# A change to a kernel

A Trainium2 kernel in raw Bass. Each change is traced through the code before it is run; then its result is given, and at the end why.

## The inputs

From the reference program:

~~~python
D_MODEL = 1024
BATCH = 1
SEQ = 256
DEPTH = 1
CHUNK = 64
N_HEADS_A = 4
HEAD_DIM_A = 64
WIDTH_A = N_HEADS_A * 2 * HEAD_DIM_A
Q_BLOCK = 128
N_HEADS_B = 8
HEAD_DIM_B = 64
WIDTH_B = N_HEADS_B * HEAD_DIM_B
N_PREV_CHUNKS = 8
REL_CLIP = 128
IN_COLS = 3 * WIDTH_A + 3 * WIDTH_B + 2 * D_MODEL
N_EXPERTS = 32
TOP_K = 4
D_FF = 1024
SWIGLU_ALPHA = 1.702
SWIGLU_LIMIT = 7.0
EXPERT_BLOCK = 128
DEEPNORM_ALPHA = (2 * DEPTH) ** 0.25
DEEPNORM_BETA = (8 * DEPTH) ** -0.25
LN_EPS = 1e-5
DEPTH_2 = 2
CONV_DIM = D_MODEL // 2
CONV_WIDTH = 3
HG_HEADS = 4
HG_DK = 128
HG_DV = (D_MODEL // 2) // HG_HEADS
HG_FDIM = HG_HEADS * HG_DK
HG_WIDTH = HG_HEADS * HG_DV
SB_HEADS = 16
SB_HEAD_DIM = D_MODEL // SB_HEADS
SB_WIDTH = SB_HEADS * SB_HEAD_DIM
D_FF_2 = 4 * D_MODEL
N_EVEN = (DEPTH_2 + 1) // 2
N_ODD = DEPTH_2 // 2
AB_IN = 3 * CONV_DIM + 2 * HG_FDIM + 2 * HG_WIDTH
AB_MIX = CONV_DIM + HG_WIDTH
EPS = 1e-6
_drawn_inputs = setup_inputs
def setup_inputs(seed=0):
    out = dict(first_inputs(seed))
    for name, value in second_inputs(seed + 1).items():
        if name != "x":
            out[name + "_2"] = value
    return out
def setup_inputs(seed=0):
    import zlib
    import numpy as np
    out = dict(_drawn_inputs(seed))
    spreads = {}
    factors = {'b_gate': 8.0,
     'lambda_q1': 24.707,
     'lambda_k1': 3.845,
     'lambda_q2': 4.682,
     'lambda_k2': 6.963,
     'subln_w': 5.234,
     'rel_bias': 8.0,
     'w_branch_b': 2.9,
     'b_router': 8.0,
     'b_exp_in': 8.0,
     'b_exp_out': 8.0,
     'norm_mix_2': 4.687,
     'norm_mlp_2': 23.16,
     'hg_norm_2': 64.0,
     'lb_logits_2': 7.597,
     'q_norm_2': 200.0,
     'k_norm_2': 200.0,
     'w_qkv_2': 8.0,
     'w_out_c_2': 8.0}
    for name, (base, spread) in spreads.items():
        noise = np.random.default_rng([zlib.crc32(name.encode()), seed]).standard_normal(out[name].shape)
        drawn = base * np.exp(spread * noise) if base else spread * noise
        out[name] = __import__('jax').numpy.asarray(drawn.astype(out[name].dtype))
    for name, factor in factors.items():
        out[name] = (out[name] * factor).astype(out[name].dtype)
    return out
~~~

## The kernel

This version passes the check below. Parts that the changes do not touch are left out, as marked.

~~~python
import math
from contextlib import ExitStack
import concourse.bass as bass
import concourse.mybir as mybir
F32 = mybir.dt.float32
F32R = mybir.dt.float32r
I32 = mybir.dt.int32
ALU = mybir.AluOpType
ACT = mybir.ActivationFunctionType
AX = mybir.AxisListType.X
ds = bass.ds
P = 128
D = 1024
S = 256
TT = S // P
KT = D // P
COLS = 512
CK = 4
RING = 4
AHEAD = 2
LOADED = AHEAD + RING
# ... lines 22 to 26 left out
HA, DA = 4, 64
HB = 8
# ... lines 29 to 32 left out
E = 32
TOPK = 4
# ... lines 35 to 38 left out
        self.nc, self.ctx, self.dram = nc, ctx, dram
        self.chunk = 0
        self.chain = 0
        self.parts = 0
    def sb(self, name, shape, dt=F32, ctx=None):
        return (ctx or self.ctx).enter_context(self.nc.sbuf_tensor(name, shape, dt))
    def sem(self, name):
        return self.ctx.enter_context(self.nc.semaphore(name))
# ... lines 47 to 83 left out
def make(nc, ctx, dram):
# ... lines 85 to 88 left out
        c.xth = c.sb("xth", [P, KT, S], F32R, ctx=early)
        c.xtl = c.sb("xtl", [P, KT, S], F32R, ctx=early)
# ... lines 91 to 97 left out
    c.psum = ctx.enter_context(nc.psum_tensor("banks", [P, 8, COLS], F32))
    c.bank = [c.psum[:, b, :] for b in range(8)]
    c.arrived = [c.sem(f"arrived{s}") for s in range(RING)]
    c.high_ready = c.sem("high_ready")
    c.low_ready = c.sem("low_ready")
# ... lines 103 to 109 left out
    c.silu = c.sb("silu_c", [P, KT, PANELS - 1 + GROUP])
    c.fold = c.sb("fold", [P, GROUP])
    c.summed = c.sem("mod_summed")
    c.folded = c.sem("mod_folded")
    c.mod_rows = nc.dram_tensor("mod_rows", [2 * PANELS, COLS], F32).ap()
# ... lines 115 to 122 left out
def load_chunk(c, sp, n, slot, src, whole=False):
    if not isinstance(n, int) or n >= RING:
        sp.wait_ge(c.used if whole else c.low_ready, n - RING + 1)
    sp.dma_start(c.raw[:, slot], src).then_inc(c.arrived[slot], 16)
# ... lines 127 to 138 left out
def split_low_half(c, dve, n, h, done):
    rows = slice(h * CK // 2, (h + 1) * CK // 2)
# ... lines 141 to 143 left out
def multiply_by_tiles(c, pe, n, k0, first_banks, last_banks, xh=None, xl=None):
    xh, xl = xh or c.xth, xl or c.xtl
    for m in range(TT):
        toks = slice(m * P, m * P + P)
        for chunk, banks in ((n, first_banks), (n + 1, last_banks)):
            pe.wait_ge(c.low_ready, chunk + 1)
            for k in range(CK):
                for j, (x, w) in enumerate(((xh, c.wh), (xh, c.wl), (xl, c.wh))):
                    mm = pe.matmul(banks[m][:, :], x[:, k0 + k, toks], w[:, chunk % RING, k], start=False,
                                   stop=k == CK - 1 and j == 2, skip_group_check=True)
            mm.then_inc(c.tile_used if m == 0 else c.used, 1)
def multiply_rows(c, pe, n, slot, k0, banks, first, last, xh=None, xl=None, long=False, turn=None,
# ... lines 156 to 158 left out
    for k in ks:
        if turn is not None and k % 2 == 0:
            pe.wait_ge(c.xl_ready, turn + (k0 + k) // 2 + 1)
        for m in range(len(banks)):
            toks = slice(m * P, m * P + P)
            for j, (x, w) in enumerate(((xh, c.wh), (xh, c.wl), (xl, c.wh))):
                mm = pe.matmul(banks[m][:, :], x[:, k0 + k, toks], w[:, slot, k],
                               start=first and k == 0 and j == 0, stop=last and k == CK - 1 and j == 2,
                               skip_group_check=long)
    if ks[-1] == CK - 1:
        mm.then_inc(c.used, 1)
def multiply_tile(c, pe, n, slot, k0, bank, m, first, done=None, last=True, turn=None):
    pe.wait_ge(c.low_ready, n + 1)
    toks = slice(m * P, m * P + P)
    for k in range(CK):
        if turn is not None and k % 2 == 0:
            pe.wait_ge(c.xl_ready, turn + FOR_ROWS.index((m, (k0 + k) // 2)) + 1)
        for j, (x, w) in enumerate(((c.xth, c.wh), (c.xth, c.wl), (c.xtl, c.wh))):
            mm = pe.matmul(bank[:, :], x[:, k0 + k, toks], w[:, slot, k], start=first and k == 0 and j == 0,
# ... lines 178 to 180 left out
def multiply_cols(c, pe, n, slot, k0, banks, first, last, xh=None, xl=None, turn=None, ready=(1, 2, 3, 4), half=None):
    xh, xl = xh or c.xth, xl or c.xtl
    pe.wait_ge(half or c.low_ready, 1 if half else n + 1)
    for k in range(CK):
# ... lines 185 to 188 left out
        for b in range(COLS // P):
            out = banks[b // 2][:, (b % 2) * S:(b % 2) * S + S]
            cols = slice(b * P, b * P + P)
            for j, (w, x) in enumerate(((c.wh, xh), (c.wh, xl), (c.wl, xh))):
                mm = pe.matmul(out, w[:, slot, k, cols], x[:, k0 + k, :],
# ... lines 194 to 196 left out
def linked(c, dve, ins):
    c.chain += 1
    ins.then_inc(c.vec_step, 1)
    dve.wait_ge(c.vec_step, c.chain)
# ... lines 201 to 205 left out
def layer_norm_dve(c, dve, v, x, gain, shift):
# ... lines 207 to 215 left out
    for m in range(TT):
        last = dve.scalar_tensor_tensor(x[:, m], x[:, m], c.mv[:, m, 0:1], gain, ALU.subtract, ALU.mult)
    linked(c, dve, last)
    dve.wait_ge(c.rs_ready, v + 1)
    for m in range(TT):
        last = dve.scalar_tensor_tensor(x[:, m], x[:, m], c.rs[:, m:m + 1], shift, ALU.mult, ALU.add)
    linked(c, dve, last)
def turn_pe(c, pe, v, x, banks, kt=KT):
# ... lines 224 to 229 left out
def turn_columns_pe(c, pe, x, at, banks, kt=4):
# ... lines 231 to 236 left out
def turn_act(c, act, v, banks, kt=KT, at=0):
# ... lines 238 to 241 left out
def turn_dve(c, dve, v, banks, kt=KT, at=0):
    for b in range(kt // 2):
        dve.wait_ge(c.xh_ready, v + b + 1)
        part = slice(at + 2 * b, at + 2 * b + 2)
        dve.tensor_tensor(c.xtl[:, part, :], banks[b][:, :].rearrange("p (k s) -> p k s", k=2),
                          c.xth[:, part, :].bitcast(F32), ALU.subtract).then_inc(c.xl_ready, 1)
def turned_all(c, pe, v, kt=KT):
    pe.wait_ge(c.xl_ready, v + kt // 2)
PANEL = 2
PANELS = 6 * D // COLS
GIVEN = 8
GIVEN_IN = (0, 0, 0, 0, 1, 1, 2, 1, 2, 1)
class ModPart:
    def __init__(self, c, layer, first, count, bank, rows, sums, name):
        self.layer, self.first, self.count, self.bank = layer, first, count, bank
        self.chunks = PANEL * count
        self.W = c.chunk
        c.parts += 1
        self.stored = 16 * c.parts
        self.number = c.parts
        self.sums = sums
        self.rows = rows
        self.loaded = c.sem(name + "bias_loaded")
        self.done = c.sem(name + "done")
        self.early = 0
        self.given = 0
    def number_of(self, j):
        return self.W + j - self.early
def ada_source(c, layer, j):
    return rows_cols(c.dram["ada_w_2"][layer], j % 2 * 512, j // 2 * COLS)
GROUP = 32
def mod_chunk(c, pe, part, j):
    if j >= part.chunks:
        return
    n = part.number_of(j)
    pe.wait_ge(c.arrived[n % RING], (n // RING + 1) * 16)
    mod_product(c, pe, part, j, c.raw[:, n % RING]).then_inc(c.used, 1)
def keep_busy(c, pe, bank, count):
    for _ in range(count):
        pe.matmul(bank[:, 0:P], c.ident[:, :], c.ident[:, :], start=True, stop=True, skip_group_check=True)
def mod_product(c, pe, part, j, rows):
    p, h = j // PANEL, j % PANEL
    for k in range(CK):
        mm = pe.matmul(c.bank[part.bank][k * GROUP:k * GROUP + GROUP, :],
# ... lines 286 to 289 left out
def mod_sums_dve(c, dve, part):
    dve.wait_ge(c.used, part.W + part.chunks - part.early)
    dve.tensor_copy(part.sums, c.bank[part.bank]).then_inc(c.summed, 1)
def mod_fold_pe(c, pe, part):
    pe.wait_ge(c.summed, part.number)
    pe.matmul(c.bank[part.bank][0:GROUP, :], c.fold[:, :], part.sums, start=True, stop=True
              ).then_inc(c.folded, 1)
def mod_passed(c, eng, split_ready, part):
    eng.wait_ge(c.used, part.W + part.chunks - part.early)
    eng.sem_inc(split_ready, part.chunks - part.early)
def mod_bias_load(c, act, part):
    lo = part.first * COLS
    act.dma_start(part.rows, c.dram["ada_b_2"][part.layer, lo:lo + part.count * COLS].rearrange(
        "(j n) -> j n", n=COLS)).then_inc(part.loaded, 16)
def mod_bias_dve(c, dve, part):
    dve.wait_ge(c.folded, part.number)
    dve.wait_ge(part.loaded, 16)
    dve.tensor_tensor(part.rows, c.bank[part.bank][0:part.count, :], part.rows, ALU.add).then_inc(part.done, 1)
def mod_turn_pe(c, pe, part, n):
    pe.wait_ge(part.done, 1)
# ... lines 310 to 320 left out
def mod_store_act(c, act, part):
    act.wait_ge(part.done, 1)
    row = part.layer * PANELS + part.first
    act.dma_start(c.mod_rows[row:row + part.count, :], part.rows).then_inc(c.mod_stored, 16)
# ... lines 325 to 329 left out
def phase_in(c):
    nc, d = c.nc, c.dram
    W = c.chunk
    panels = 10
    after = panels * 2
# ... lines 335 to 338 left out
    c.subln = c.sb("subln", [P, 128], ctx=c.mix)
    c.lam = c.sb("lam", [P, 4], ctx=c.mix)
# ... lines 341 to 347 stand in the diff
    x_loaded = [c.sem(f"x_loaded{m}") for m in range(TT)]
    bias_loaded = c.sem("bias_loaded")
# ... lines 350 to 358 left out
    cols_turned = c.sem("in_cols_turned")
    evacuated = c.sem("in_evacuated")
# ... lines 361 to 369 stand in the diff
        return sum(GIVEN_IN[0:p + 1])
    with ExitStack() as local, nc.Block() as block:
# ... lines 372 to 384 left out
        def _(sp):
# ... lines 386 to 408 left out
            for n in range(LOADED, after + RING):
                if n % 2 == 0 and n // 2 - 2 < panels:
                    p = n // 2 - 2
                    for i in range(given_last(p - 1), given_last(p)):
# ... lines 413 to 416 left out
                        else:
                            sp.wait_ge(c.given_taken, i - 1)
                        sp.dma_start(given_rows[i % 2][:, :, :], ada_source(c, 0, i)).then_inc(given_loaded[i % 2], 16)
# ... lines 420 to 424 left out
        def _(pool):
# ... lines 426 to 430 left out
            def done(ins):
# ... lines 432 to 435 left out
            pool.memset(c.silu[:, :, :], 0.0).then_inc(silu_zero, 1)
            pool.memset(selector, 0.0).then_inc(silu_zero, 1)
# ... lines 438 to 501 left out
        def _(dve):
# ... lines 503 to 531 left out
            def given_chunk(i):
# ... lines 533 to 540 left out
                for k in range(CK):
                    scale = c.silu[:, h * CK + k, PANELS - 1:PANELS]
# ... lines 543 to 550 left out
            for p in range(panels):
# ... lines 552 to 580 left out
                for b in range(2):
# ... lines 582 to 588 left out
                    else:
                        g = slice((p - 6) * COLS, (p - 5) * COLS)
                        last = dve.tensor_tensor(c.gates[:, b, g], banks[b][:, :], c.gates[:, TT - 1, g], ALU.add)
# ... lines 592 to 623 left out
ATTENDED = 2 * HA + HB
def load_first(c, sp, n):
    layer, e, which = first_chunks()[n]
# ... lines 627 to 631 left out
    units = ATTENDED
# ... lines 633 to 636 left out
    weighed = c.unit_weighed = c.sem("weighed")
# ... lines 638 to 640 left out
    kept = c.unit_kept = c.sem("kept")
# ... lines 642 to 646 left out
    block = c.block
# ... lines 648 to 654 left out
        total = c.sb("total", [P, 2, 2], ctx=local)
# ... lines 656 to 659 left out
        part = c.first_part = ModPart(c, 0, 0, FIRST_MOD, 7, c.acts[0:FIRST_MOD, :, :].rearrange("p k s -> p (k s)"), a[:, 0].rearrange("p j s -> p (j s)"), "mod0a_")
        part.early = part.given = GIVEN
        W, after = part.W, part.chunks - GIVEN
        @block.sync
        def _(sp):
            wa, wb = d["w_branch_a"][0], d["w_branch_b"][0]
            for n in range(RING, after):
                load_chunk(c, sp, W + n, n % RING, ada_source(c, 0, GIVEN + n), True)
            for n in range(after, after + 4):
                load_chunk(c, sp, W + n, n % RING, rows_cols((wb, wa)[(n - after) // 2], 0, n % 2 * COLS), True)
            sp.wait_ge(maxed, units)
            load_first(c, sp, 1)
            for n in range(after + 4, after + LOADED):
                load_chunk(c, sp, W + n, n % RING, rows_cols(d["w_out"][0], 0, n % 2 * COLS))
                if n == after + 4:
                    sp.wait_ge(kept, units)
                    load_first(c, sp, 0)
            for j, name in enumerate(("ln1_g", "ln1_b")):
                sp.dma_start(norm[:, j, :], d[name][0].partition_broadcast(P)).then_inc(c.ln_loaded, 16)
# ... lines 679 to 855 left out
    c.place = c.sb("place", [P, TT, PASSES, E], ctx=c.moe)
    c.place_of = c.place[:, :, :, :].rearrange("p m b e -> p m (b e)")
def phase_merge(c):
    nc, d = c.nc, c.dram
    W = c.chunk
    after = 8
# ... lines 862 to 876 left out
    block = c.block
    half_used = c.sem("half_used")
    first = c.first_part
    with ExitStack() as local:
# ... lines 881 to 887 left out
        before = c.sb("before", [P, P], ctx=local)
        ones = c.sb("ones", [P, P], ctx=local)
        number = c.sb("number", [P, E], ctx=local)
# ... lines 891 to 894 left out
        gate = c.sb("gate", [P, TT, TOPK], ctx=local)
# ... lines 896 to 901 left out
        def _(sp):
            for n in range(LOADED, after):
                load_chunk(c, sp, W + n, n % RING, rows_cols(w_out, 512, n % 2 * COLS))
            sp.wait_ge(c.mod_stored, first.stored)
            sp.wait_ge(c.mod_turned, 1)
            sp.wait_ge(merged, 4)
            load_first(c, sp, 2)
            for j in range(2):
                sp.wait_ge(c.low_ready, W + after - RING + 2 * j + 2)
                load_first(c, sp, 7 + j)
            for j in range(2):
                sp.wait_ge(c.used, W + after - RING + 2 * j + 2)
                load_first(c, sp, 3 + 2 * j)
                load_first(c, sp, 4 + 2 * j)
            load_first(c, sp, 9)
        @block.gpsimd
        def _(pool):
            pool.wait_ge(c.folded, 1)
            pool.memset(ones[:, :], 1.0).then_inc(tri_step, 1)
            pool.wait_ge(tri_step, 1)
            pool.affine_select(out=before[:, :], in_=ones[:, :], compare_op=ALU.is_gt, fill=0.0, base=0,
                               pattern=[[1, P]], channel_multiplier=-1).then_inc(tri_step, 1)
            pool.wait_ge(tri_step, 2)
            pool.iota(number[:, :], pattern=[[1, E]], base=0, channel_multiplier=0,
                      allow_small_or_imprecise_dtypes=True).then_inc(tri_step, 1)
            pool.iota(c.slot_number[:, :], pattern=[[0, 2], [1, CAP]], base=1, channel_multiplier=0,
                      allow_small_or_imprecise_dtypes=True).then_inc(tri_step, 1)
# ... lines 929 to 1046 left out
        def weights_dve(dve):
# ... lines 1048 to 1052 left out
            for m in range(TT):
                last = dve.tensor_tensor(hit[:, m], hit[:, m], gate[:, m].unsqueeze(2).to_broadcast([P, TOPK, E]),
# ... lines 1055 to 1131 left out
HALF = 64
# ... lines 1133 to 1141 left out
        def sem(signal):
            return c.sem("item_" + signal)
# ... lines 1144 to 1147 left out
        self.weighed = sem("weighed")
# ... lines 1149 to 1176 left out
        bank = c.bank[hid_banks(c, par) + g]
# ... lines 1178 to 1290 left out
def order_of(more, later=True):
# ... lines 1292 to 1300 left out
def phase_experts(c):
    nc, d = c.nc, c.dram
    W = c.chunk
# ... lines 1304 to 1311 left out
    c.weighed = c.sb("weighed", [P, TT, SLOTS], ctx=c.exp)
# ... lines 1313 to 1334 left out
    block = c.block
# ... lines 1336 to 1340 left out
    with ExitStack() as local:
# ... lines 1342 to 1427 left out
        def _(pe):
# ... lines 1429 to 1446 left out
            for m, h, rows in groups:
                pe.matmul(c.bank[2 * m + h], weight_t[rows], bias_out[rows], start=True, stop=False,
                          skip_group_check=True)
# ... lines 1450 to 1493 left out
def spill_bodies(c):
# ... lines 1495 to 1498 left out
    def items(eng, name, body):
        count = eng.alloc_register("spill_seq_" + name)
# ... lines 1501 to 1580 left out
def make_second(c):
    c.gate = c.sb("gate_rows", [P, 2, D], ctx=c.two)
    c.diag = c.sb("diag", [P, TT, P], ctx=c.two)
    c.ht = c.sb("ht", [P, KT, S], ctx=c.two)
    c.gain_cols = c.sb("gain_cols", [P, KT], ctx=c.two)
# ... lines 1586 to 1591 stand in the diff
    c.tile_used = c.sem("tile_used")
    c.tiles = 0
# ... lines 1594 to 1600 left out
def norm_apply_dve(c, dve, v, m, source, gain, shift):
    linked(c, dve, dve.scalar_tensor_tensor(c.x[:, m].rearrange("p (h n) -> p h n", h=2), source, c.mv[:, m, 0:1],
                                            gain.rearrange("p (h n) -> p h n", h=2), ALU.subtract, ALU.mult))
# ... lines 1604 to 1617 left out
    dve.tensor_scalar(c.diag[:, m, :], c.ident[:, :], c.rs[:, m:m + 1], None, ALU.mult).then_inc(c.h_ready, 1)
SCAN_MOD = 4
# ... lines 1620 to 1627 stand in the diff
    for name, count in SECOND:
        if k < count:
# ... lines 1630 to 1636 stand in the diff
                return rows_cols(c.dram[name][0], k % 2 * 512, AB_ORDER[k // 2] * COLS)
            if name in ("out_c_first", "out_c_last"):
                return rows_cols(c.dram["w_out_c_2"][0], 0 if name == "out_c_first" else 512, k * COLS)
            if name == "w_out_ab_2":
                return rows_cols(c.dram[name][0], k // 2 * 512, k % 2 * COLS)
            return rows_cols(c.dram[name][0], k % 2 * 512, k // 2 * COLS)
        k -= count
def taken_whole(c, n):
    k = n - c.second
    for name, count in SECOND:
        if k < count:
# ... lines 1648 to 1654 left out
def load_static(c, sp, first, end):
    for n in range(c.chunk + first, c.chunk + end):
        load_chunk(c, sp, n, n % RING, static_source(c, n), taken_whole(c, n - RING))
# ... lines 1658 to 1680 left out
def chunks(t):
    flat = t.rearrange("p h s -> p (h s)") if len(t.shape) == 3 else t
    return flat.rearrange("p (h c s) -> p h c s", h=HG, c=CH)
def bounds_first_dve(c, dve):
    linked(c, dve, dve.tensor_tensor(c.tail[:, :], c.lb_in[:, 0], c.lb_in[:, 1], ALU.max))
    linked(c, dve, dve.tensor_tensor(c.tail[:, :], c.tail[:, :], c.lb_in[:, 2], ALU.max))
    dve.tensor_tensor(c.lb[:, :, :], c.lb_in[:, :, :], c.tail[:, :].unsqueeze(1).to_broadcast([P, 3, HG]),
                      ALU.subtract).then_inc(c.lb_step, 1)
# ... lines 1689 to 1729 left out
def phase_project_ab(c):
    nc, d = c.nc, c.dram
    W = c.chunk
# ... lines 1733 to 1741 left out
    panels = 7
# ... lines 1743 to 1767 left out
    mod_rows = c.sb("mod1a_rows", [SCAN_MOD, COLS], ctx=cm)
    part = c.scan_part = ModPart(c, 1, 0, SCAN_MOD, 7, mod_rows[:, :], c.kk[1][:, 0:2].rearrange("p h s -> p (h s)"),
                                 "mod1a_")
    part.early = BEFORE
    part.W = c.chunk + 2 * panels
# ... lines 1773 to 1777 left out
    block = c.block
    if True:
        @block.sync
        def _(sp):
            for n in range(BEFORE):
                if n % 2 == 0:
                    sp.wait_ge(ring.used, free(EXPERT_SLOTS - 5 + n // 2))
                sp.dma_start(gap[:, n], ada_source(c, 1, n)).then_inc(gap_loaded[n // 2], 16)
                if n == 0:
                    for j, name in enumerate(("ln2_g", "ln2_b")):
                        sp.dma_start(c.ln2[:, j, :], d[name][0].partition_broadcast(P)).then_inc(c.ln2_loaded, 16)
            for n in range(RING):
                if n % 2 == 0:
                    sp.wait_ge(ring.used, free(EXPERT_SLOTS - 1 - RING // 2 + n // 2))
                load_chunk(c, sp, W + n, (W + n) % RING, static_source(c, W + n))
            spill_sp(sp)
            sp.wait_ge(c.moe_summed, 2)
            sp.wait_ge(c.mod_stored, c.first_part.stored)
            gate_load(c, sp, 0)
            load_static(c, sp, RING, 2 * panels + RING)
        @block.gpsimd
        def _(pool):
            pool.wait_ge(c.moe_summed, 2)
            steps = 0
            def done(x):
# ... lines 1803 to 1876 left out
        def _(dve):
# ... lines 1878 to 1902 left out
            for p in range(panels):
# ... lines 1904 to 1924 left out
                for b in range(2):
# ... lines 1926 to 1930 left out
                    elif p == 2:
                        last = dve.tensor_tensor(c.ac[:, tiles, :], wide, c.ac[:, tiles, :], ALU.mult)
# ... lines 1933 to 1936 left out
                    else:
                        last = dve.tensor_tensor(outs[p][:, b, :], bank, outs[p][:, b, :], ALU.mult)
                last.then_inc(evacuated, 1)
                if p == 2:
# ... lines 1941 to 1945 left out
                    for back in (1, 2):
                        for k in range(4):
                            last = dve.scalar_tensor_tensor(c.ya[:, k, back:S], c.ac[:, k, 0:S - back],
# ... lines 1949 to 1974 left out
def phase_recur(c):
    nc, d = c.nc, c.dram
    W = c.chunk + PANEL * SCAN_MOD - BEFORE
    levels = len(WIDTHS)
    masked = c.sem("masked")
    summed = c.sem("summed")
# ... lines 1981 to 1983 left out
    block = c.block
    with ExitStack() as local:
        qq, kk, key = c.qq, c.kk, c.key
        kk0, kk1 = kk
        part = c.scan_part
        sq = c.sb("hsq", [P, TT, HG], ctx=local)
        @block.sync
        def _(sp):
            load_static(c, sp, RING, part.chunks - BEFORE + 4 + LOADED)
            sp.wait_ge(c.mod_stored, part.stored)
        @block.gpsimd
        def _(pool):
            for l in range(3, levels - 1):
                span_dve(c, pool, l)
        @block.scalar
        def _(act):
# ... lines 2000 to 2014 left out
            for h in range(HG):
                act.wait_ge(c.turned, 24 + h // 2 + 1)
                x = act.activation(c.xth[:, 4 + h, :], c.bank[4 + h // 2][:, h % 2 * S:h % 2 * S + S], ACT.Copy,
                                   scale=c.hnorm[:, h:h + 1])
# ... lines 2019 to 2025 left out
        def _(dve):
# ... lines 2027 to 2064 left out
            for m in range(TT):
                for h in range(HG):
                    head = slice(h * P, h * P + P)
                    last = dve.scalar_tensor_tensor(c.v[:, m, head], c.bank[4 + m][:, head], sq[:, m, h:h + 1],
# ... lines 2069 to 2087 left out
        def _(pe):
            def pairs(l):
# ... lines 2090 to 2094 left out
                for m in range(TT if l < levels - 1 else 1):
                    for h in range(HG):
                        m2 = m if l < levels - 1 else 1
                        mm = pe.matmul(c.bank[2 * (l % 2) + m][:, h * P:h * P + P], k[:, h, m * P:m * P + P],
                                       q[:, h, m2 * P:m2 * P + P], start=True, stop=True)
                mm.then_inc(c.paired, 1)
            def sums(l):
                pe.wait_ge(masked, l + 1)
                for m in range(TT if l < levels - 1 else 1):
                    for h in range(HG):
                        m2 = m if l < levels - 1 else 1
                        mm = pe.matmul(c.bank[4 + m2][:, h * P:h * P + P],
                                       c.h[:, l - levels + 2, (m * HG + h) * P:(m * HG + h + 1) * P],
                                       c.v[:, m, h * P:h * P + P], start=l < levels - 1 and h == 0, stop=True,
                                       skip_group_check=True)
# ... lines 2110 to 2126 left out
    c.chunk = W + 4
# ... lines 2128 to 2148 left out
        self.turn, self.order, self.lead, self.banks = turn, order, lead, banks
        self.layer, self.j = layer, j
# ... lines 2151 to 2170 left out
        part, toks = slice(2 * b, 2 * b + 2), slice(m * P, m * P + P)
# ... lines 2172 to 2208 left out
                                      (c.bank[1], c.bank[4], c.bank[5], c.bank[6])), 0, 0)
def qkv_entry(c):
# ... lines 2211 to 2216 stand in the diff
    c.square_ready = c.sem("square_ready")
    c.act_ready = c.sem("act_ready")
def phase_mlp(c, layer):
    nc, d = c.nc, c.dram
    W = c.chunk
    last_phase = layer == 1
    done = layer * 2 * QUARTERS
    entry = mlp_entry(c, layer)
    n_chunks = QUARTERS * QUARTER
    block = c.block
    with ExitStack() as local:
        c.h = c.sb(f"h_mlp{layer}", [P, TT, D], ctx=local)
        relu = c.sb(f"relu{layer}", [P, 2, CK, S], ctx=local)
# ... lines 2230 to 2235 stand in the diff
        def _(sp):
# ... lines 2237 to 2250 stand in the diff
            def quarter(i, more):
                def high_of(j):
                    if j < QUARTER or more:
                        split_high(c, act, i * QUARTER + (W + j), i * (QUARTER // RING) + ((W + j) // RING + 1),
                                   (W + j) % RING)
                for p in range(2):
                    high_of(2 * p + 2)
                    high_of(2 * p + 3)
                    act.wait_ge(c.used, i * QUARTER + (W + 2 * p + 2))
                    act.wait_ge(c.act_ready, i * 2 + (done + p + 1))
                    act.activation(relu[:, p], panel_banks(p), ACT.Relu).then_inc(c.relu_ready, 1)
                    act.wait_ge(c.relu_ready, i * 2 + (done + p + 3))
                    act.activation(ah[:, CK * p:CK * p + CK, :], relu[:, p], ACT.Square).then_inc(c.act_high, 1)
                for j in range(6, 10):
                    high_of(j)
            with act.Fori(0, QUARTERS - 1) as i:
                quarter(i, True)
            quarter(QUARTERS - 1, not last_phase)
            if not last_phase:
                norm_act(c, act, 1, c.h, qkv_entry(c))
        @block.vector
        def _(dve):
            dve.sem_inc(c.act_ready, 2) if layer == 0 else None
            def quarter(i, more):
                def low_of(j):
                    if j < QUARTER or more:
                        split_low(c, dve, i * QUARTER + (W + j), (W + j) % RING)
# ... lines 2278 to 2283 stand in the diff
                    dve.wait_ge(c.square_ready, i * 2 + (done + p + 1))
                    dve.wait_ge(c.act_high, i * 2 + (done + p + 1))
                    part = slice(CK * p, CK * p + CK)
                    dve.tensor_tensor(al[:, part, :], square[:, :, :], ah[:, part, :].bitcast(F32), ALU.subtract
# ... lines 2288 to 2295 stand in the diff
                add_early_tile_dve(c, dve, banks, c.gate[:, 1])
                for h in range(2):
                    dve.wait_ge(c.used, W + n_chunks - 1 + h)
                    gate_add_dve(c, dve, 1, h, banks[h][1], c.gate[:, 1])
            else:
                gain_dve(c, dve, 1, 0)
                add_tiles_dve(c, dve, 1, W + n_chunks, banks, c.gate[:, 1], qkv_entry(c))
        @block.tensor
        def _(pe):
            for m in range(TT):
                scale_turn_tile_pe(c, pe, entry, TT + 2 * TT * layer, m)
            def quarter(i, first, last):
                for p in range(2):
                    pe.wait_ge(c.relu_ready, i * 2 + (done + p + 1))
                    for h in range(2):
                        j = 2 * p + h
                        multiply_cols(c, pe, i * QUARTER + (W + j), (W + j) % RING, h * CK,
                                      c.bank[4 + 2 * p:6 + 2 * p], h == 0, h == 1,
                                      turn=entry.turn if first and p == 0 else None, ready=BOTH_TILES)
                for h in range(2):
                    pe.wait_ge(c.act_ready, i * 2 + (done + h + 3))
                    for p in range(2):
                        j = 4 + 2 * h + p
                        if not (last and h == 1):
                            multiply_rows(c, pe, i * QUARTER + (W + j), (W + j) % RING, h * CK,
                                          (c.bank[p], c.bank[2 + p]), first and h == 0, False, ah, al, True)
                if last:
                    multiply_by_tiles(c, pe, i * QUARTER + (W + QUARTER - 2), CK, (c.bank[0], c.bank[2]),
                                      (c.bank[1], c.bank[3]), ah, al)
            quarter(0, True, False)
            with pe.Fori(1, QUARTERS - 1) as i:
                quarter(i, False, False)
            quarter(QUARTERS - 1, False, True)
    c.chunk += n_chunks
SB = 16
SD = D // SB
def phase_qkv(c):
    nc, d = c.nc, c.dram
    W = c.chunk
    panels = 6
    gains_loaded = c.sem("gains_loaded")
    evacuated = c.qkv_evacuated = c.sem("qkv_evacuated")
# ... lines 2338 to 2344 stand in the diff
    c.v16 = c.sb("v16", [P, TT, D], ctx=cm)
    c.qt = c.sb("qt", [P, KT, S], ctx=cm)
    c.kt = c.sb("kt", [P, KT, S], ctx=cm)
    c.start = c.sb("start_sb", [P, S], ctx=cm)
    block = c.block
    with ExitStack() as local:
        c.h = c.sb("h_qkv", [P, TT, D], ctx=local)
        tokens = c.sb("qk", [P, 2, TT, D], ctx=local)
        gain = c.sb("qk_gain", [P, 2, SD], ctx=local)
        ss = c.sb("head_ss", [P, TT * SB], ctx=local)
        heads = tokens[:, :, :, :].rearrange("p t m (h n) -> p t (m h) n", n=SD)
# ... lines 2356 to 2360 left out
        def _(sp):
            load_static(c, sp, LOADED, 2 * panels + RING)
        @block.gpsimd
        def _(pool):
            pool.wait_ge(c.x_ready, SEEN + 2 * SEEN_EACH)
            pool.memset(c.start[:, :], 0.0).then_inc(started, 1)
            pool.wait_ge(started, 1)
            pool.affine_select(out=c.start[:, :], in_=c.start[:, :], compare_op=ALU.not_equal, fill=1.0, base=P - 1,
                               pattern=[[-1, S]], channel_multiplier=1).then_inc(started, 1)
            pool.wait_ge(started, 2)
        @block.scalar
        def _(act):
            for j, name in enumerate(("q_norm_2", "k_norm_2")):
                act.dma_start(gain[:, j, :], d[name][0].partition_broadcast(P)).then_inc(gains_loaded, 16)
            for p in range(panels):
                for n in split_with(p):
                    high(c, act, W + n)
                if p in (1, 3):
# ... lines 2379 to 2381 left out
                                   ).then_inc(squares, 1)
                    act.wait_ge(head_rv, t + 1)
# ... lines 2384 to 2390 stand in the diff
        @block.vector
        def _(dve):
            for p in range(panels):
                if p == 1:
                    dve.wait_ge(gains_loaded, 32)
                    linked(c, dve, dve.tensor_scalar(gain[:, 0], gain[:, 0], SD ** -0.5, None, ALU.mult))
# ... lines 2397 to 2400 left out
                if p == panels - 1:
# ... lines 2402 to 2421 left out
        def _(pe):
# ... lines 2423 to 2433 left out
            for p in range(panels):
# ... lines 2435 to 2439 left out
                if p in (3, 5):
                    t = p // 2 - 1
                    pe.wait_ge(normed, t + 1)
                    for k in range(KT):
                        if t == 1 and k % 2 == 0:
                            pe.wait_ge(qk_kept, k // 2 + 1)
# ... lines 2446 to 2448 left out
                        if k % 2:
                            x.then_inc(qk_turned, 1)
    c.chunk += 2 * panels
def phase_stick(c):
# ... lines 2453 to 2459 stand in the diff
    swept = c.sem("swept")
    weighed = c.unit_weighed
# ... lines 2462 to 2464 left out
    kept = c.unit_kept
    edge = c.sem("edge")
    o_high = c.sem("o_high")
    first_used = c.sem("out_c_first_used")
    block = c.block
    with ExitStack() as local:
        c.h = c.sb("h_stick", [P, TT, D], ctx=local)
        beta = c.sb("beta", [P, 3, 2, S], ctx=local)
        rest = c.sb("one_minus_beta", [P, 2, 2, S + 1], ctx=local)
# ... lines 2474 to 2488 stand in the diff
            pool.wait_ge(scored, ATTENDED + 1)
            for m in range(TT):
                pool.memset(rest[:, m, :, P * (m + 1):P * (m + 1) + 1], 0.0).then_inc(edge, 1)
        @block.tensor
        def _(pe):
            def scores(u):
# ... lines 2495 to 2497 left out
                for j in range(2):
                    half = slice(j * 64, j * 64 + 64)
                    mm = pe.matmul(c.bank[2 * m + j][:, 0:w], c.qt[half, u // 2, m * P:m * P + P],
                                   c.kt[half, u // 2, 0:w], start=True, stop=True)
                mm.then_inc(scored, 1)
            def flip(u):
                pe.wait_ge(weighed, ATTENDED + u + 1)
                if u >= 2:
                    pe.wait_ge(keyed, ATTENDED + u - 1)
                for j in range(2):
                    for k in range(u % 2 + 1):
                        t = pe.transpose(c.bank[4 + u % 2][:, (2 * j + k) * P:(2 * j + k) * P + P],
# ... lines 2510 to 2522 stand in the diff
            pe.wait_ge(c.qkv_evacuated, 6)
            pe.wait_ge(c.qk_kept, KT // 2 + 1)
            scores(0)
            for u in range(units):
# ... lines 2527 to 2538 stand in the diff
            pe.wait_ge(broken, units - 1)
# ... lines 2540 to 2546 stand in the diff
            first_half(1, 0)
            first_half(1, 1, first_used)
            mod_turn_pe(c, pe, part, 2)
            pe.wait_ge(kept, ATTENDED + units)
            multiply_by_tiles(c, pe, W, CK, c.bank[0:2], c.bank[2:4])
        @block.scalar
        def _(act):
            mod_bias_load(c, act, part)
            def split(u):
                z = c.psum[:, 2 * (u % 2):2 * (u % 2) + 2, 0:width(u)]
                act.wait_ge(scored, ATTENDED + u + 1)
                if u >= 3:
                    act.wait_ge(flipped, ATTENDED + u - 2)
# ... lines 2560 to 2562 left out
                act.activation(rest[:, u % 2, :, 0:width(u)], z, ACT.Sigmoid, scale=-1.0).then_inc(broken, 1)
            def key(u):
                act.wait_ge(flipped, ATTENDED + u + 1)
                if u >= 2:
                    act.wait_ge(mixed, ATTENDED + u - 1)
                w = width(u)
                act.activation(at[:, u % 2].rearrange("p (j k) -> p j k", j=2)[:, :, 0:w],
                               c.bank[4 + u % 2].rearrange("p (j k) -> p j k", j=2)[:, :, 0:w], ACT.Copy
# ... lines 2571 to 2585 stand in the diff
            high(c, act, W + 1)
            act.wait_ge(c.mod_stored, part.stored)
# ... lines 2588 to 2594 left out
        def _(dve):
            dve.wait_ge(edge, TT)
            def weigh(u):
                w = width(u)
                dve.wait_ge(broken, u + 1)
                if u >= 1:
                    dve.wait_ge(weighed, ATTENDED + u)
                for j in range(2):
                    x = dve.tensor_tensor_scan(later[:, j, 0:w][:, ::-1], rest[:, u % 2, j, 1:w + 1][:, ::-1],
                                               c.start[:, S - w:S][:, ::-1], 0.0, ALU.mult, ALU.add)
                x.then_inc(swept, 1)
                dve.wait_ge(swept, u + 1)
                b = beta[:, u % 3, :, 0:w]
# ... lines 2608 to 2624 stand in the diff
            mod_keep_dve(c, dve, part, 2)
            gain_dve(c, dve, 1, 1)
            dve.wait_ge(c.mod_loaded, 64)
            low(c, dve, W + 2)
            add_tiles_dve(c, dve, 2, W + 2, (c.bank[0:2], c.bank[2:4]), c.gate[:, 0], mlp_entry(c, 1))
            low(c, dve, W + 3)
    c.chunk = W + 2
# ... lines 2632 to 2634 left out
    def _(sp):
        seen = SEEN + 3 * SEEN_EACH
        for m in range(TT):
            for h in range(2):
                cols = slice(h * COLS, h * COLS + COLS)
                sp.wait_ge(c.x_ready, seen + 2 * m + h + 1)
                sp.dma_start(out[0, m * P:m * P + P, cols], c.x[:, m, cols]).then_inc(stored, 16)
        sp.wait_ge(stored, 2 * 16 * TT)
# ... lines 2643 to 2688 left out
~~~

## The check

Each version is built for the chip and then run in the instruction-level simulator with its race detector on. The run must end, and the outputs must be finite and agree with the reference within bounds. A version can fail by a data race, a semaphore race, a deadlock, NaN or inf, wrong values, a read of memory that it has not written, or a refusal by the build. The simulator fills memory that was never written with NaN and refuses most reads of bytes that still belong to an earlier tile. The race detector takes semaphore waits and drains, with what follows from them, as order. Queue order serves between TensorE's matmuls and transposes, except in the row-tile case below; on another engine it does not order a compute instruction's write after an earlier compute instruction's read, whatever the distance. It also counts as data races, when nothing orders them, two engines on one PSUM bank and 32-partition quadrant, reads included; two matmuls from different row tiles of one tiling mode into one bank and quadrant; and two Pool instructions in which different Q7 cores both read or both write the same 16 partitions, the cores being counted from each operand's start partition. A wait on an engine's compute instruction covers its earlier compute instructions. Most reads of SBUF or PSUM bytes last written under another tensor's name are refused, padding included.

## Change 1, to the kernel above

~~~diff
--- before.py
+++ after.py
@@ -341,7 +341,7 @@
     prod = c.at[:, 0, 256:256 + 2 * DA].rearrange("p (j n) -> p j n", j=2)
     cv, sig = [c.stats[:, m].rearrange("p a b -> p (a b)")[:, 0:KT] for m in range(TT)]
     c_loaded = c.sem("c_loaded")
-    silu_zero = c.sem("silu_zero")
+    silu_zero = c.silu_zero = c.sem("silu_zero")
     silu_step = c.silu_step = c.sem("silu_step")
     lam_step = c.sem("lam_step")
     rel_rows = nc.dram_tensor("rel_rows", [HB, 512], F32).ap()
@@ -361,9 +361,9 @@
     gates_ready = c.gates_ready = c.sem("gates_ready")
     kinds = "TTNTTNNNNN"
     outs = [c.qka[:, 0], c.qka[:, 1], c.va, c.qkb[:, 0], c.qkb[:, 1], c.vb]
-    given_loaded = [c.sem(f"given_loaded{i}") for i in range(2)]
+    given_loaded = c.given_loaded = [c.sem(f"given_loaded{i}") for i in range(2)]
     c.given_taken = c.sem("given_taken")
-    given_added = c.sem("given_added")
+    given_added = c.given_added = c.sem("given_added")
     selector = c.mod_cols[:, 1, 0:PANELS - 1 + GROUP]
     given_sums = [c.at[:, m] for m in range(2)]
     def given_last(p):
@@ -1586,6 +1586,7 @@
     c.ss = c.sb("ss2", [P, TT], ctx=c.two)
     c.half_ss = c.sb("half_ss", [P, 2, TT], ctx=c.two)
     c.first_ss = c.sb("first_ss", [P, TT], ctx=c.two)
+    c.selector = c.sb("late_selector", [P, STICK_MOD - 1 + GROUP], ctx=c.two)
     c.x_ready = c.sem("x_ready")
     c.squared = c.sem("squared")
     c.h_ready = c.sem("h2_ready")
@@ -1620,8 +1621,9 @@
 STICK_MOD = PANELS - SCAN_MOD
 MOD_LEVELS = (0, 1, 2, 3, 6, 7)
 BEFORE = 2
+LATE = 16
 SECOND = (("w_in_ab_2", 14), ("mod1c", PANEL * SCAN_MOD - BEFORE), ("w_out_ab_2", 4), ("mlp0", 32),
-          ("w_qkv_2", 12), ("out_c_first", 2), ("mod1b", PANEL * STICK_MOD), ("out_c_last", 2), ("mlp1", 32))
+          ("w_qkv_2", 12), ("out_c_first", 2), ("mod1b", PANEL * STICK_MOD - LATE), ("out_c_last", 2), ("mlp1", 32))
 AB_ORDER = (0, 1, 2, 3, 4, 6, 5)
 def static_source(c, n):
     k = n - c.second
@@ -1630,7 +1632,7 @@
             if name == "mod1c":
                 return ada_source(c, 1, BEFORE + k)
             if name == "mod1b":
-                return ada_source(c, 1, SCAN_MOD * PANEL + k)
+                return ada_source(c, 1, SCAN_MOD * PANEL + LATE + k)
             if name in ("mlp0", "mlp1"):
                 return mlp_source(c, int(name[3]), k // 8, k % 8)
             if name == "w_in_ab_2":
@@ -2211,6 +2213,38 @@
     return Entry(34, FOR_ROWS, 2, (c.bank[4:8], c.bank[4:8]), 1, 0)
 QUARTERS = 4
 QUARTER = 8
+def late_chunk_dve(c, dve, j):
+    if j >= LATE:
+        return
+    p, h = j // PANEL, j % PANEL
+    dve.wait_ge(c.given_loaded[j % 2], 16 * ((GIVEN + j) // 2 + 1))
+    for k in range(CK):
+        scale, rows, total = c.silu[:, h * CK + k, PANELS - 1:PANELS], c.late_in[:, j % 2, k], c.late_sums[p]
+        if h == 0 and k == 0:
+            x = dve.tensor_scalar(total, rows, scale, None, ALU.mult)
+        else:
+            if k == 0:
+                dve.wait_ge(c.given_taken, GIVEN + j)
+            x = dve.scalar_tensor_tensor(total, rows, scale, total, ALU.mult, ALU.add)
+        if k < CK - 1:
+            linked(c, dve, x)
+    x.then_inc(c.given_taken, 1)
+def late_load(c, sp, j):
+    if j >= LATE:
+        return
+    if j >= 2:
+        sp.wait_ge(c.given_taken, GIVEN + j - 1)
+    sp.dma_start(c.late_in[:, j % 2], ada_source(c, 1, SCAN_MOD * PANEL + j)).then_inc(c.given_loaded[j % 2], 16)
+def late_select_pe(c, pe, part):
+    pe.wait_ge(c.given_taken, GIVEN + LATE)
+    pe.wait_ge(c.silu_zero, 5)
+    panels = LATE // PANEL
+    for p in range(panels):
+        g = p % CK
+        mm = pe.matmul(c.bank[7][g * GROUP:g * GROUP + GROUP, :],
+                       c.selector[:, STICK_MOD - 1 - p:STICK_MOD - 1 - p + GROUP], c.late_sums[p],
+                       start=p < CK, stop=LATE == part.chunks and p >= panels - CK, skip_group_check=True)
+    mm.then_inc(c.given_added, 1)
 def make_mlp(c):
     c.relu_ready = c.sem("relu_ready")
     c.act_high = c.sem("act_high")
@@ -2230,6 +2264,11 @@
         square = c.sb(f"square{layer}", [P, CK, S], ctx=local)
         ah = c.sb(f"act_h{layer}", [P, KT, S], F32R, ctx=local)
         al = c.sb(f"act_l{layer}", [P, KT, S], F32R, ctx=local)
+        if layer == 0:
+            c.late_in = c.sb("late_in", [P, 2, CK, COLS], ctx=local)
+            late = c.sb("late_sums", [P, STICK_MOD - 2, COLS], ctx=local)
+            c.late_sums = [late[:, p] for p in range(STICK_MOD - 2)] + [c.gate[:, 0, h * COLS:h * COLS + COLS]
+                                                                        for h in range(2)]
         def panel_banks(p):
             return c.psum[:, 4 + 2 * p:6 + 2 * p, :].rearrange("q b (k s) -> q (b k) s", k=2)
         @block.sync
@@ -2237,14 +2276,27 @@
             def load(i, q, j):
                 load_chunk(c, sp, i * QUARTER + (W + q * QUARTER + j), (W + j) % RING,
                            mlp_source(c, layer, i + q, j))
-            with sp.Fori(0, QUARTERS - 1) as i:
-                for j in range(LOADED, QUARTER):
-                    load(i, 0, j)
-                for j in range(LOADED):
-                    load(i, 1, j)
-            for n in range(n_chunks - QUARTER + LOADED, n_chunks + LOADED):
-                if not last_phase or n < n_chunks:
+            if last_phase:
+                with sp.Fori(0, QUARTERS - 1) as i:
+                    for j in range(LOADED, QUARTER):
+                        load(i, 0, j)
+                    for j in range(LOADED):
+                        load(i, 1, j)
+                for n in range(n_chunks - QUARTER + LOADED, n_chunks):
                     load_chunk(c, sp, W + n, (W + n) % RING, static_source(c, W + n))
+                return
+            late_load(c, sp, 0)
+            late_load(c, sp, 1)
+            for n in range(LOADED, n_chunks + LOADED):
+                load_chunk(c, sp, W + n, (W + n) % RING, static_source(c, W + n))
+                for late in {7: (2, 3), 1: (-1,), 3: (0,), 5: (1,)}.get(n % QUARTER, ()):
+                    late_load(c, sp, 5 * (n // QUARTER) + late)
+        @block.gpsimd
+        def _(pool):
+            if layer == 0:
+                pool.memset(c.selector[:, :], 0.0).then_inc(c.silu_zero, 1)
+                pool.wait_ge(c.silu_zero, 4)
+                pool.memset(c.selector[:, STICK_MOD - 1:STICK_MOD], 1.0).then_inc(c.silu_zero, 1)
         @block.scalar
         def _(act):
             act.sem_inc(c.relu_ready, 2) if layer == 0 else None
@@ -2278,6 +2330,9 @@
                 for p in range(2):
                     low_of(2 * p + 2)
                     low_of(2 * p + 3)
+                    for late in ((0, 1), (2,))[p]:
+                        if not last_phase:
+                            late_chunk_dve(c, dve, 5 * i + late)
                     dve.wait_ge(c.relu_ready, i * 2 + (done + p + 3))
                     dve.wait_ge(c.act_ready, i * 2 + (done + p + 2))
                     dve.tensor_tensor(square[:, :, :], relu[:, p], relu[:, p], ALU.mult).then_inc(c.square_ready, 1)
@@ -2288,8 +2343,14 @@
                                       ).then_inc(c.act_ready, 1)
                 for j in range(6, 10):
                     low_of(j)
-            with dve.Fori(0, QUARTERS - 1) as i:
-                quarter(i, True)
+                    if not last_phase and j % 2:
+                        late_chunk_dve(c, dve, 5 * i + 3 + j // 9)
+            if last_phase:
+                with dve.Fori(0, QUARTERS - 1) as i:
+                    quarter(i, True)
+            else:
+                for i in range(QUARTERS - 1):
+                    quarter(i, True)
             quarter(QUARTERS - 1, not last_phase)
             banks = (c.bank[0], c.bank[2]), (c.bank[1], c.bank[3])
             if last_phase:
@@ -2338,7 +2399,7 @@
     squares = c.sem("head_squares")
     head_rv, head_rs = c.sem("head_rv"), c.sem("head_rs")
     normed = c.sem("head_normed")
-    qk_turned = c.sem("qk_turned")
+    qk_turned = c.qk_turned = c.sem("qk_turned")
     qk_kept = c.qk_kept = c.sem("qk_kept")
     started = c.sem("start_step")
     cm = c.sbctx
@@ -2384,7 +2445,7 @@
                     act.activation(ss[:, :], ss[:, :], ACT.Sqrt).then_inc(head_rs, 1)
                 if p in (3, 5):
                     t = p // 2 - 1
-                    for b in range(4):
+                    for b in range(4) if t == 0 else (0, 1, 3):
                         act.wait_ge(qk_turned, 4 * t + b + 1)
                         act.activation((c.qt, c.kt)[t][:, 2 * b:2 * b + 2, :],
                                        c.bank[4 + b].rearrange("p (k s) -> p k s", k=2), ACT.Copy).then_inc(qk_kept, 1)
@@ -2453,7 +2514,7 @@
     nc, d = c.nc, c.dram
     A = c.chunk
     c.chunk += 2
-    W = c.chunk + PANEL * STICK_MOD
+    W = c.chunk + PANEL * STICK_MOD - LATE
     units = SB
     scored = c.unit_scored
     broken = c.sem("broken")
@@ -2474,15 +2535,16 @@
         later = c.sb("later", [P, 2, S], ctx=local)
         at = c.sb("weights_t", [P, 2, 512], ctx=local)
         mod_rows = c.sb("mod1b_rows", [STICK_MOD, COLS], ctx=local)
-        part = ModPart(c, 1, SCAN_MOD, STICK_MOD, 7, mod_rows[:, :], later[:, :, :].rearrange("p j s -> p (j s)"), "mod1b_")
+        part = ModPart(c, 1, SCAN_MOD, STICK_MOD, 4, mod_rows[:, :], c.late_sums[0], "mod1b_")
         def width(u):
             return P * (u % 2 + 1)
-        mixture = c.bank[6][:, 0:P]
+        def mixture(u):
+            return c.bank[6 + u % 2][:, 0:P]
         def place(t, u):
             return t[:, u // 2, u % 2 * P:u % 2 * P + P]
         @block.sync
         def _(sp):
-            load_static(c, sp, RING - 2, part.chunks + 2 + LOADED)
+            load_static(c, sp, RING - 2, part.chunks - LATE + 2 + LOADED)
             sp.wait_ge(c.mod_stored, part.stored)
         @block.gpsimd
         def _(pool):
@@ -2510,13 +2572,17 @@
                                          beta[:, u % 3, j, k * P:k * P + P], c.ident[:, :])
                 t.then_inc(flipped, 1)
             def mix(u):
+                if u >= 2:
+                    pe.wait_ge(kept, ATTENDED + u - 1)
+                if u == 1:
+                    pe.wait_ge(part.done, 1)
+                if u < units - 2:
+                    keep_busy(c, pe, c.bank[6 + u % 2], 1)
                 pe.wait_ge(keyed, ATTENDED + u + 1)
-                if u >= 1:
-                    pe.wait_ge(kept, ATTENDED + u)
                 for k in range(u % 2 + 1):
                     for j in range(2):
                         v0 = (u // 2 * 2 + j) * SD
-                        mm = pe.matmul(mixture[j * SD:j * SD + SD], c.v16[:, k, v0:v0 + SD],
+                        mm = pe.matmul(mixture(u)[j * SD:j * SD + SD], c.v16[:, k, v0:v0 + SD],
                                        at[:, u % 2, (2 * j + k) * P:(2 * j + k) * P + P],
                                        start=k == 0, stop=k == u % 2, skip_group_check=True)
                 mm.then_inc(mixed, 1)
@@ -2527,12 +2593,19 @@
                 if u + 1 < units:
                     scores(u + 1)
                 if u == 0:
+                    pe.wait_ge(c.qk_kept, KT // 2 + 3)
+                    late_select_pe(c, pe, part)
+                if u == 2:
                     pe.wait_ge(c.qk_kept, KT)
-                mod_chunk(c, pe, part, u)
+                if u == 1:
+                    keep_busy(c, pe, c.bank[7], 4)
                 if u >= 2:
                     mix(u - 2)
                 if u >= 1:
                     flip(u - 1)
+                if u == 1:
+                    pe.wait_ge(c.summed, part.number)
+                    pe.matmul(c.bank[7][0:GROUP, :], c.fold[:, :], part.sums, start=True, stop=True).then_inc(c.folded, 1)
             def first_half(p, m, done=None):
                 multiply_tile(c, pe, A + p, (A + p) % RING, 0, c.bank[2 * p + m], m, True, done, last=False)
             pe.wait_ge(kept, ATTENDED + units // 2)
@@ -2540,7 +2613,6 @@
             first_half(0, 0)
             mix(units - 2)
             flip(units - 1)
-            mod_fold_pe(c, pe, part)
             first_half(0, 1, first_used)
             mix(units - 1)
             pe.wait_ge(broken, units)
@@ -2571,15 +2643,17 @@
                                ).then_inc(keyed, 1)
             def keep_high(u):
                 act.wait_ge(mixed, ATTENDED + u + 1)
-                act.activation(place(c.xth, u), mixture, ACT.Copy).then_inc(o_high, 1)
+                act.activation(place(c.xth, u), mixture(u), ACT.Copy).then_inc(o_high, 1)
             for u in range(units + 1):
                 if u < units:
                     split(u)
+                if u == 0:
+                    act.activation(c.kt[:, 4:6, :], c.bank[6].rearrange("p (k s) -> p k s", k=2), ACT.Copy
+                                   ).then_inc(c.qk_kept, 1)
                 if u >= 2:
                     keep_high(u - 2)
                 if u >= 1:
                     key(u - 1)
-            mod_passed(c, act, c.high_ready, part)
             mod_store_act(c, act, part)
             high(c, act, W)
             keep_high(units - 1)
@@ -2608,17 +2682,19 @@
                 dve.tensor_tensor(b, b, later[:, :, 0:w], ALU.mult).then_inc(weighed, 1)
             def keep_low(u):
                 dve.wait_ge(o_high, u + 1)
-                dve.tensor_tensor(place(c.xtl, u), mixture, place(c.xth, u).bitcast(F32), ALU.subtract
+                dve.tensor_tensor(place(c.xtl, u), mixture(u), place(c.xth, u).bitcast(F32), ALU.subtract
                                   ).then_inc(kept, 1)
+            dve.wait_ge(c.given_added, GIVEN // PANEL + 1)
+            dve.tensor_copy(part.sums, c.bank[7]).then_inc(c.summed, 1)
             for u in range(units):
                 weigh(u)
+                if u == 0:
+                    dve.wait_ge(c.folded, part.number)
+                    dve.wait_ge(part.loaded, 16)
+                    dve.tensor_tensor(part.rows, c.bank[7][0:part.count, :], part.rows, ALU.add).then_inc(part.done, 1)
                 if u >= 2:
                     keep_low(u - 2)
-            mod_passed(c, dve, c.low_ready, part)
-            dve.wait_ge(weighed, ATTENDED + units)
-            mod_sums_dve(c, dve, part)
             keep_low(units - 2)
-            mod_bias_dve(c, dve, part)
             low(c, dve, W)
             keep_low(units - 1)
             low(c, dve, W + 1)
~~~

### Trace

**Step 1. Hunks in order.**
- phase_in: `silu_zero`, `given_loaded`, `given_added` become attributes of `c`.
- make_second: new `c.selector` [P, 39] in `c.two`.
- `LATE = 16`; "mod1b" drops to 2*8-16 = 0 ring chunks; its source index shifts by LATE.
- New `late_chunk_dve`, `late_load`, `late_select_pe`.
- phase_mlp layer 0: `late_in` (16 KiB), `late_sums` (six panels, 12 KiB, in `local`) plus `c.gate[:, 0]` halves as panels 6 and 7. The SP and DVE loops are unrolled, and Pool builds the selector.
- phase_qkv: ACT skips the b=2 copy for t=1.
- phase_stick: W shrinks by LATE; part.bank 7 becomes 4; sums become `late_sums[0]`; mixture alternates banks 6/7. Select, copy, fold and bias on bank 7 move to units 0 and 1; `keep_busy` is added; the kept wait is loosened; `mod_passed` is removed; ACT copies bank 6 at u=0.

**Step 2. Are the given counts continuous?** phase_in uses eight loads over two slots, so each `given_loaded` reaches 64. Late j=0 and j=1 both wait 16*((8+j)//2+1) = 80, and j=15 waits 16*12 = 192 on slot 1, its twelfth load. `late_load` j waits `given_taken >= 8+j-1`, so chunk j-2 is finished before its slot is rewritten. For an h=1 chunk, `dve.wait_ge(c.given_taken, GIVEN + j)` orders the read of `total` after the previous chunk's last write; the other links use `linked`. The constants agree with the printed phase_in wait `i - 1`.

**Step 3. Can SP and DVE block each other in mlp0?** SP issues late 0, 1, then loads n=6, 7, late 2, 3, loads 8, 9, late 4, loads 10, 11, late 5, loads 12, 13, late 6, loads 14, 15, late 7, 8, and so on; n=27 gives late 15. DVE in quarter 0 does low 2, 3, late 0, 1, low 4, 5, late 2, low 6, 7, late 3, low 8, 9, late 4. Load 7 needs chunks up to 3 split, which precede late 0. Late 2 needs late 0; late 3 needs late 1. Late 4 follows load 9 (chunks up to 5 split) and needs late 2. In quarter 1, late 6 needs load 13 (chunks up to 9 split) and late 4, both past; late 8 needs late 6. In quarter 3, late 15 is taken at p=0, after load 27 (up to 23 split). Every dependency points backwards, so no cycle appears. `linked` needs static counts, and the layer 0 loop is unrolled accordingly.

**Step 4. Do late_sums survive their context?** They are allocated in mlp0's `local`, then qkv and stick reuse that space. Offsets from mlp0's base: h 8192, relu 8192, square 4096, ah 8192, al 8192, late_in 16384, so `late_sums` starts at 53248. qkv: v16, qt, kt 24576, start 1024, h 8192, tokens 16384, gain 512, ss 128: 50816. Stick: 25600 + h 8192 + beta 6144 + rest 4112 + later 2048 + at 4096 + mod_rows 2048 = 52240. Given the same base, both stay below 53248, so the bytes keep the name `late_sums`. The base and the total space depend on lines left out.

`c.gate[:, 0]` as panels 6 and 7 is rewritten by the stick gate load only after the mod rows are stored, hence after the select.

**Step 5. Selector and select.** Pool's first memset takes `silu_zero` to 4 if phase_in left 3; two increments are printed and the rest is left out. The one sits at column 7, and window 7-p places it in row p. Panels 0 to 3 start the four quadrants of bank 7; 4 to 7 add. Rows sum properly through `c.fold`. The wait `given_added` 5 matches four panels in phase_in plus one, though those increments are not printed.

**Step 6. qk_kept.** t=0 gives 1 to 4; b=0, 1, 3 for t=1 give 5, 6, 7; the stick copy gives 8. `scores(4)`, the first reader of kt tile 2, which b=0 does not hold, runs at loop u=3, after the u=2 wait for 8. kt tiles 4, 5 are read later still. Bank 7's copy is number 7, and `pe.wait_ge(c.qk_kept, KT // 2 + 3)` waits for it before `late_select_pe`. Bank 6's copy was turned before the b=3 wait for 8. mix(0) on bank 6 runs at u=2 after the wait. These accesses are ordered.

**Step 7. Who touches bank 7 at units 0 and 1?** PE queue, with scores(0) ahead:
- u=0: `scores(1)`, `pe.wait_ge(c.qk_kept, KT // 2 + 3)`, `late_select_pe` into all four quadrants, `given_added` = 5.
- u=1: `scores(2)`, then `keep_busy(c, pe, c.bank[7], 4)`, then `flip(0)`, then `pe.wait_ge(c.summed, part.number)` and the fold into bank 7.

DVE queue: `dve.wait_ge(c.given_added, GIVEN // PANEL + 1)`, `dve.tensor_copy(part.sums, c.bank[7])` with `summed`, then weigh(0).

`keep_busy` multiplies ident by ident with `start=True` into `bank[:, 0:P]`, all 128 partitions of bank 7, the same columns that hold the select result. Is it ordered after the DVE copy? The wait on `summed` comes after it. `flip(0)` waits `weighed`, which would cover the copy, but it too comes later. That leaves only `scores(2)`, whose wait lies in lines 2495 to 2497, left out.

**Step 8. Could scores(2) carry the order?** It overwrites banks 0 and 1, last read by ACT in split(0), whose final read increments `broken`. The printed reuse of these banks, `pe.wait_ge(broken, units - 1)` ahead of `first_half(0, 0)`, uses that semaphore. split(0) as printed waits for `scored`; its other visible waits on another engine's progress begin at u >= 3, and lines 2560 to 2562 are left out. Nothing printed in ACT's path to `broken` = 1 depends on DVE's copy. DVE meanwhile also waits `edge`, set by Pool after scores, which can delay the copy further. So the write of bank 7 by PE and the read by DVE have no printed order: a race on the same bytes, and the bank x quadrant conflict the Trainium skill's PSUM page describes. If the write came first, the first 128 columns of every panel would also be corrupted.

**Step 9. Remaining places.** The fold waits `summed`; the bias waits `folded`; mix(1) on bank 7 waits `part.done`. Later `keep_busy` calls in mix(u) follow the wait `kept >= ATTENDED + u - 1`, so DVE has released that bank. `at[:, u % 2]` is guarded by key's `mixed` wait. Part bank 4: flip(14) was its last use, and key(14) precedes key(15), which mix(15) waits for, before `mod_turn_pe`. Chunk numbering drops 16 in W and in SECOND, and `mod_passed` goes with it; `part.chunks - LATE` is 0 in the load range.

**Step 10. Weighing.** The one access without an order is `keep_busy` into bank 7 at u=1, ahead of the `summed` wait, against DVE's copy of bank 7. Only an unseen wait in `scores` could close it, and the bank reuse argues for `broken`, which does not. Unseen semaphore totals, base and space carry smaller risks. The forecast is a data race on PSUM bank 7.

Verdict before the run: it fails with a data race (chance of passing: 10 in 100).

### Result

The version failed with a data race.

~~~text
PsumBankConflict: PSUM bank conflict (core 0): DVE READ(banks) and the earlier PE WRITE(banks) both use PSUM bank 7, partitions 0-31, and nothing orders them: the earlier instruction is PE instruction #5796 and engine DVE is only synchronized with PE instructions through #5790.
Prior Instruction I-10370 :  PE Matmult out=[dt.float32@banks_set+3584:[[4096, 128], [1, 128]]] in=[dt.float32@ident_set:[[128, 128], [1, 128]], dt.float32@ident_set:[[128, 128], [1, 128]]] start_tensor_calc=True stop_tensor_calc=True tile_size=(128, 128) tile_position=(0, 0) 
Current Instruction I-10914 : DVE TensorCopy wait:S[given_added]>=5 out=[dt.float32@late_sums_set:[[3072, 128], [1, 512]]] in=[dt.float32@banks_set+3584:[[4096, 128], [1, 512]]]  update:S[mod_summed]++1
~~~

## Trying a fix

Step 7 found this: PE #5796 is a `keep_busy` matmul at u=1, writing bank 7. DVE's I-10914 copies that bank, its `given_added>=5` covering PE only through #5790. Filler belongs in bank 5, released by the count-seven `qk_kept` wait and next overwritten by `flip(1)`.

~~~diff
--- before.py
+++ after.py
@@ -2599,5 +2599,5 @@
                     pe.wait_ge(c.qk_kept, KT)
                 if u == 1:
-                    keep_busy(c, pe, c.bank[7], 4)
+                    keep_busy(c, pe, c.bank[5], 4)
                 if u >= 2:
                     mix(u - 2)
~~~

Bank 7 then stays untouched from the select until the fold, which waits for `summed`. Bank 5's last reader, qkv copy number 6, precedes the count of 7 that PE awaited at u=0; `flip(1)` follows in PE's queue and `key(1)` waits for `flipped`. No count or allocation changes. Later `keep_busy` calls follow `kept`, `part.done` or the `qk_kept` wait for 8. Remaining risk is a fault hidden later, around bank 4's modulation turn or left-out totals. Chance of passing: 83 in 100.

The patched version passed the check.

The run confirms that filler matmuls in bank 5 leave no conflict that the check reports; the patched version was not run on a chip. The patch cures the fault: nothing of PE writes bank 7 between the select and the fold's wait for `summed`. It adds no wait and gives up no part of the change, since the four matmuls stay at the same place in the queue.

## Why change 1 failed

The rule is that two engines on one PSUM bank and 32-partition quadrant need an order between them; the check states it, and the Trainium skill's PSUM page agrees. Before the change, `mod_fold_pe` put the wait for `summed` ahead of the next write to the modulation bank.

A run on a chip could go wrong, depending on the timing: the page reports a hardware error and wrong data for colliding reads, and an early write replaces columns 0 to 127 of the select result (not run).

The trace in hindsight. The forecast was right, by the true cause. Step 7 decided it, setting the four matmuls on bank 7 before the `summed` wait; step 8 followed them to the race.

Step 8 left one door open, the waits of `scores` in left-out lines. The message closes it: nothing orders DVE's read and PE's write.

Steps 4 and 5 rested partly on left-out lines: the common base, the total space, the `silu_zero` total and the `given_added` increments. The patched version keeps those lines and passes, so these doubts are settled for the simulator. The trace named no second fault, and the runs showed none.

To carry over. When filler matmuls are added to keep the TensorE busy, find which other engine last has to read or write their target bank and quadrants, and check that a wait that covers that access stands before the filler in the TensorE queue, not after it.
